# A change to a kernel

A Trainium2 kernel in raw Bass. Each change is traced through the code before it is run; then its result is given, and at the end why.

## The inputs

From the reference program:

~~~python
D_MODEL = 2048
BATCH = 1
SEQ = 256
DEPTH = 2
EXPAND = 2
D_INNER = EXPAND * D_MODEL
PLE_DIM = 256
N_MIXERS = 2
POOL_WINDOWS = (2, 4, 8, 16)
N_POOL_GROUPS = len(POOL_WINDOWS)
POOL_GROUP_DIM = D_INNER // N_POOL_GROUPS
LRU_HEADS = 16
LRU_BLOCK = D_INNER // LRU_HEADS
CONV_WIDTH = 4
LRU_C = 8.0
RMS_EPS = 1e-6
N_POOL_LAYERS = (DEPTH + 1) // 2
N_LRU_LAYERS = DEPTH // 2
MLA_HEADS = 8
MLA_NOPE = 128
MLA_ROPE = 64
MLA_QK = MLA_NOPE + MLA_ROPE
MLA_V = 128
MLA_Q_RANK = 512
MLA_KV_RANK = 512
MLA_WIDTH = MLA_HEADS * MLA_V
ROPE_THETA = 10000.0
Q_BLOCK = 128
SGU_GROUPS = 8
SGU_CHUNK = 128
SGU_WIDTH = 1024
SGU_GROUP_DIM = SGU_WIDTH // SGU_GROUPS
GLA_HEADS = 4
GLA_DK = 128
GLA_DV = 256
GLA_GATE_RANK = 16
GLA_TAU = 16.0
GLA_CHUNK = 128
GLA_WIDTH = GLA_HEADS * GLA_DV
N_BRANCH = 3
BRANCH_WIDTH = 1024
EPS = 1e-6
IN_COLS = sum(IN_SIZES)
IN_SPLITS = tuple(int(c) for c in np.cumsum(IN_SIZES)[:-1])
_drawn_inputs = setup_inputs
def setup_inputs(seed=0):
    out = dict(first_inputs(seed))
    for name, value in second_inputs(seed + 1).items():
        if name != "x":
            out[name + "_2"] = value
    return out
def setup_inputs(seed=0):
    import zlib
    import numpy as np
    out = dict(_drawn_inputs(seed))
    spreads = {}
    factors = {'conv_b': 3.203,
     'lru_ba': 8.0,
     'lru_bx': 8.0,
     'g_ple_in': 3.72,
     'norm_g_2': 8.0,
     'mla_cq_norm_2': 8.0,
     'mla_ckv_norm_2': 8.0,
     'mla_w_uq_2': 3.654,
     'mla_q_norm_2': 8.0,
     'mla_k_norm_2': 8.0,
     'sgu_v_norm_2': 8.0,
     'sgu_b_s_2': 8.0,
     'gla_w_a2_2': 5.455,
     'gla_b_a_2': 8.0,
     'gla_o_norm_2': 8.0}
    for name, (base, spread) in spreads.items():
        noise = np.random.default_rng([zlib.crc32(name.encode()), seed]).standard_normal(out[name].shape)
        drawn = base * np.exp(spread * noise) if base else spread * noise
        out[name] = __import__('jax').numpy.asarray(drawn.astype(out[name].dtype))
    for name, factor in factors.items():
        out[name] = (out[name] * factor).astype(out[name].dtype)
    return out
~~~

## The kernel

This version passes the check below. Parts that the changes do not touch are left out, as marked.

~~~python
from contextlib import ExitStack
import numpy as np
import concourse.bass as bass
from concourse import mybir
P = 128
HALF = P // 2
T = 256
D = 2048
DI = 4096
ND = D // P
NI = DI // P
PLE = 256
NP_ = PLE // P
# ... lines 14 to 27 left out
PAD = 16
TAPS = 4
HEADS = 16
# ... lines 31 to 42 left out
class Product:
    def __init__(self, depth, operand):
        self.depth, self.operand = depth, operand
class Stage:
    def __init__(self, name, products, turns, readers):
        self.name, self.products, self.turns, self.readers = name, products, turns, readers
# ... lines 49 to 54 left out
        self.units = tile // UNIT_TILES
        self.width = len(products)
# ... lines 57 to 60 left out
        self.fed = name in FED
# ... lines 62 to 75 left out
    def link(self, eng, ins):
        ins.then_inc(self.sem, 1)
        self.steps += 1
        eng.wait_ge(self.sem, self.steps)
class Side:
    def __init__(self, *works):
        self.works = [[w, next(w, None)] for w in works]
    def run(self, now):
        for w in self.works:
            while w[1] is not None and w[1] <= now:
                w[1] = next(w[0], None)
    def finished(self):
        return all(w[1] is None for w in self.works)
def wait(eng, sem, value):
    if value > 0:
        eng.wait_ge(sem, value)
# ... lines 92 to 112 left out
def build(nc, weights, x_in, p_in, channels, inv_counts, tables, positions, w_a2, w_s, b_s, x_scratch,
          out):
    with ExitStack() as ctx:
# ... lines 116 to 125 left out
        val = sb("val", [P, 4, T])
# ... lines 127 to 137 left out
        with ExitStack() as temps:
            taps_in = sb("taps_in", [P, 2, PAD + T], F32, temps)
            p_raw = sb("p_raw", [P, NP_, T], F32, temps)
# ... lines 141 to 148 left out
        def place(name, at, shape, dt=F32):
# ... lines 150 to 153 left out
        inner, wide = place("inner", 0, [P, NI, 2 * T], F32R), place("wide", 64, [P, NI, T])
        o_buf, x_buf = wide[:, 0:ND, :], wide[:, ND:NI, :]
# ... lines 156 to 190 left out
        pm = ctx.enter_context(nc.psum_tensor("pm", [P, 3, 2 * T], F32))
        raw_in = [sem(f"raw_in{s}") for s in range(SLOTS)]
        hi_done, lo_done, pe_mark = sem("hi_done"), sem("lo_done"), sem("pe_mark")
        dve_read, act_read = sem("dve_read"), sem("act_read")
        act_ready, res_ready = sem("act_ready"), sem("res_ready")
        pool_done, tile_split = sem("pool_done"), sem("tile_split")
        chan_in, counts_in, consts_ready, x_loaded, x_saved = (
            sem("chan_in"), sem("counts_in"), sem("consts_ready"), sem("x_loaded"), sem("x_saved"))
        x_first = [sem(f"x_first{b}") for b in range(4)]
        p_loaded, p_hi, p_ready = sem("p_loaded"), sem("p_hi"), sem("p_ready")
# ... lines 201 to 211 left out
        turned, turn_read = sem("turned"), sem("turn_read")
# ... lines 213 to 228 left out
        dve_chain, pool_chain = Chain(sem("dve_chain")), Chain(sem("pool_chain"))
        def col(name, m, n=1):
            c = COLUMN[name]
            return chan[:, c + m:c + m + n]
        from_xs = lambda turn, k: xs[:, k, :]
        from_inner = lambda turn, k: inner[:, k, :]
        stages = []
        def stage(name, products, turns, signals, count=None, readers=None):
            s = Stage(name, products, turns, readers or "D" * len(products))
            s.layer = layer
            s.counts = {}
            s.signals, s.count = signals, count or turns * len(products)
            s.n_banks = {"lru": LRU_BANKS, "squared": ALL_BANKS, "plain": ALL_BANKS}.get(name, BANKS)
            s.by_rows = s.fed or name == "squared" and layer == 1
            stages.append(s)
        for layer in range(2):
            if layer == 0:
                stage("window", [Product(ND, from_xs) for _ in range(4)], NI // 4, "p")
                stage("pooled", [Product(8, lambda turn, k: inner[:, turn * 8 + k, :])
# ... lines 248 to 254 stand in the diff
                            for _ in range(4)] + [Product(ND, from_xs) for _ in range(2)]
                stage("lru", lru, HEADS // 4, "t q p", count=NI,
                      readers="AAAADD" * 4)
            stage("squared", [Product(NI, from_inner) for _ in range(4)], ND // 4, "p", readers="AAAA")
            stage("plain", [Product(NP_, lambda turn, k: xs[:, ND - NP_ + k, :]) for _ in range(16)], 1, "",
                  readers="AAAD" * 4)
            stage("gate", [Product(ND, from_xs) for _ in range(4)], ND // 4, "t q p")
            stages[-1].counts = {"t": ND, "q": ND, "p": ND - 1}
        for layer in (2, 3):
            four = lambda: [Product(ND, from_xs) for _ in range(4)]
# ... lines 265 to 283 left out
        COUNTED = {"t": act_ready, "q": res_ready, "p": pool_done}
        unit0 = bank0 = mark0 = 0
        read0 = {"D": 0, "A": 0}
        base = dict.fromkeys(COUNTED, 0)
# ... lines 288 to 330 left out
        READ = {"D": dve_read, "A": act_read}
        def read_of(s, i, j):
            e = s.readers[j]
            return READ[e], i * s.readers.count(e) + (s.read0[e] + s.readers[:j + 1].count(e))
# ... lines 335 to 339 left out
        def occupant(s, i, j):
            n, b = stages.index(s), s.bank(i, j)
            while True:
                j -= 1
                if j < 0:
                    i, j = i - 1, s.width - 1
                if i < 0:
                    n -= 1
                    if n < 0:
                        return None
                    s = stages[n]
# ... lines 351 to 361 stand in the diff
                return [(0, u + 1)]
            return [(i, j) for j, p in enumerate(s.products) if p.last_unit == u]
        def before(s, i, j):
            return (i, j - 1) if j else (i - 1, s.width - 1)
        @block.sync
        def _(sp):
            def load(n, slot):
                if n >= n_units:
                    return
                wait(sp, lo_done, n - SLOTS + 1)
# ... lines 372 to 376 left out
            def store(i, j0, j1):
                s = stages[-1]
                sp.wait_ge(*read_of(s, i, j1 - 1))
                m = slice(i * 4 + j0, i * 4 + j1)
                sp.dma_start(out[:, m, :], x_buf[:, m, :]).then_inc(out_done, 16)
# ... lines 382 to 392 left out
            sp.wait_ge(out_done, 16 * (s.turns + 3))
        @block.tensor
        def _(pe):
            def products(s, i, ready, after, side):
                tile = 0
                for j, p in enumerate(s.products):
                    bank = product_bank(s, i, j)
                    held = occupant(s, i, j)
                    if held is not None:
                        pe.wait_ge(*read_of(*held))
# ... lines 403 to 429 left out
            def mean_square(l, which, source):
                wait(pe, root_ready, norms[l, which])
# ... lines 432 to 435 left out
            def first_turn(s, operand, ready, after_unit):
                for j in range(4):
                    held = occupant(s, 0, j)
                    if held is not None:
                        pe.wait_ge(*read_of(*held))
                width = 8 if s.fed else 4
# ... lines 442 to 460 left out
            def fed_turn(s, f, which):
# ... lines 462 to 465 left out
                first_turn(s, xs, lambda k: pe.wait_ge(xs_ready, f * ND + k + 1), mean_of_x)
            def turn_tiles(c, use, r, source):
                wait(pe, turn_read, (c * 3 + use) * 4 + r - 1)
# ... lines 469 to 472 left out
                ins.then_inc(turned, 1)
            def latent_norms(c):
                yield 16
                pe.wait_ge(pool_done, ends[c + 2, "latent"]["p"])
                mean_square(c + 2, "cq", [acc[:, :]])
                yield 18
                mean_square(c + 2, "ckv", [acc_kv[:, :]])
            def gla_scored(c, n):
# ... lines 481 to 495 left out
                if half:
                    nc.tensor.matmul(pm[:, 1, 3 * P:4 * P], g_d[n % 2][:, 3, 0:P], g_q[:, 3, P:2 * P],
                                     start=True, stop=True)
                    wait(pe, gla_normed, c * G_HEADS + h)
# ... lines 500 to 514 left out
            def gla(c):
                yield -16
                pe.wait_ge(small_in, 16 * (c + 1))
                pe.wait_ge(tables_in, 16)
                pe.wait_ge(*read_end(named[c + 2, "rope_k"]))
                wait(pe, att_done, c * A_HEADS)
                for h in range(G_HEADS):
                    ins = nc.tensor.matmul(pm[:, h // 2, (h % 2) * T:(h % 2 + 1) * T],
                                           wa2[:, h * P:(h + 1) * P], ka, start=True, stop=True)
                ins.then_inc(gla_logit, 1)
                for r in range(4):
                    yield r
                    if r == 0:
                        pe.wait_ge(gla_arg, c + 1)
                        pe.wait_ge(*read_end(named[c + 2, "gv"]))
                    turn_tiles(c, 0, r, v_gla[:, (r % 2) * 4:(r % 2) * 4 + 4, :])
                for n in range(2 * G_HEADS):
                    yield scored_at(n)
                    gla_scored(c, n)
            def gla_results(c):
                for h in range(G_HEADS):
                    yield scored_at(2 * h + 2) - 2
                    gla_output(c, h)
                    yield max(scored_at(2 * h + 2), 20)
                    pe.wait_ge(gla_sq, c * G_HEADS + h + 1)
                    mean_square(c + 2, f"gla{h}", [g_sq[:, 0, :], g_sq[:, 1, :]])
            def spatial_gate(c):
                yield 50
                pe.wait_ge(pool_done, ends[c + 2, "vb"]["p"])
                pe.wait_ge(gla_scores_read, (c + 1) * 2 * G_HEADS)
                for tb in range(2):
                    ins = nc.tensor.matmul(pm[:, 0, tb:tb + 1], acc[:, tb * P:(tb + 1) * P],
                                           mean_d[:, 0:1], start=(tb == 0), stop=(tb == 1),
                                           skip_group_check=True)
                ins.then_inc(sgu_ms, 1)
                for r in range(4):
                    yield 52 + r
                    if r == 0:
                        pe.wait_ge(sgu_var, c + 1)
                    turn_tiles(c, 1, r, s_v[r % 2])
                for g in range(S_GROUPS):
                    q = c * S_GROUPS + g
                    yield 57 + 2 * (g // 2)
                    if g == 0:
                        pe.wait_ge(sgu_w, c + 1)
                        pe.wait_ge(turn_read, c * 12 + 8)
                    if g >= 2:
                        pe.wait_ge(sgu_read, q - 1)
                    for chunk in range(2):
                        ins = nc.tensor.matmul(pm[:, g % 2, chunk * P:(chunk + 1) * P],
                                               s_vt[:, chunk, g * P:(g + 1) * P], w_st[:, g, :],
                                               start=True, stop=True)
                    ins.then_inc(sgu_mix, 1)
            def attention_sums(c, r):
                pe.wait_ge(att_qsq, 4 * c + r + 1)
                half = r % 2
                for tb in range(2):
                    tok = slice(tb * P, (tb + 1) * P)
                    at = tb * 8 + half * 4 if r < 2 else 16 + half * 8 + tb * 4
# ... lines 574 to 583 left out
            def attention_spread(c, r):
# ... lines 585 to 589 left out
                for b in range(8):
                    at = (b % 2) * T + (b // 4) * P
# ... lines 592 to 594 left out
            def attention_scores(c, h):
# ... lines 596 to 602 left out
                for tb in range(2):
                    keys = slice(0, (tb + 1) * P)
                    o_ = pm[:, 0, 0:P] if tb == 0 else pm[:, 0, P:3 * P]
# ... lines 606 to 658 left out
            side = None
            pe.wait_ge(consts_ready, 1)
            feeds = 0
            for n, s in enumerate(stages):
# ... lines 663 to 687 left out
                elif s.name == "gv":
                    side = Side(latent_norms(l - 2), gla(l - 2), gla_results(l - 2), spatial_gate(l - 2),
# ... lines 690 to 702 left out
                if s.name == "mix":
                    assert side.finished()
                    side = None
        @block.scalar
        def _(sc):
# ... lines 708 to 770 left out
            def root(l, which, width=D, eps=eps_col):
                q = norms[l, which]
                sc.wait_ge(ms_ready, q + 1)
                wait(sc, rstd_ready, q)
                nc.scalar.activation(rms[:], ms_bank[:, 0:T], ACT.Sqrt, scale=D / width,
                                     bias=eps).then_inc(root_ready, 1)
# ... lines 777 to 780 left out
            def read_turned(c, use, r, dest, scale=None):
                sc.wait_ge(turned, (c * 3 + use) * 4 + r + 1)
# ... lines 783 to 788 left out
            def latent_norms(c):
                yield 17
                root(c + 2, "cq", RANK)
                yield 19
                root(c + 2, "ckv", RANK)
            def gla_decays(c, n):
# ... lines 795 to 797 left out
                nc.scalar.activation(d, d, ACT.Exp, scale=-1.0).then_inc(gla_decay, 1)
            def gla(c):
                yield -14
                sc.wait_ge(gla_arg, c + 1)
                act_chain.link(sc, nc.scalar.activation(g_e, g_x, ACT.Abs))
                yield -13
                act_chain.link(sc, nc.scalar.activation(g_e, g_e, ACT.Exp, scale=-1.0))
                yield -12
                nc.scalar.activation(g_e, g_e, ACT.Ln, bias=ones_col).then_inc(gla_exp, 1)
                for n in range(2 * G_HEADS):
                    yield scored_at(n) - 4
                    gla_decays(c, n)
            def gla_results(c):
                for r in range(4):
                    yield 1 + r
                    read_turned(c, 0, r, g_v)
                for h in range(G_HEADS):
                    yield scored_at(2 * h + 2) - 1
                    sc.wait_ge(gla_out, c * G_HEADS + h + 1)
                    nc.scalar.activation(g_sq.rearrange("p a b -> p (a b)"), pm[:, 2, :],
                                         ACT.Square).then_inc(gla_sq, 1)
                    yield max(scored_at(2 * h + 2) + 1, 21)
                    root(c + 2, f"gla{h}", 2 * P, eps128_col)
            def spatial_gate(c):
                yield 49
                sc.wait_ge(gla_scores, (c + 1) * 2 * G_HEADS)
                sc.dma_start(w_st[:], w_s[c]).then_inc(sgu_in, 16)
                sc.dma_start(b_st[:], b_s[c]).then_inc(sgu_in, 16)
                for r in range(4):
                    yield 53 + r
                    if r == 0:
                        sc.wait_ge(sgu_rstd, c + 1)
                    read_turned(c, 1, r, s_vt, s_rstd)
            def attention(c):
                for r in range(4):
                    yield 58 + 2 * r
                    if r == 0:
                        sc.wait_ge(*read_end(named[c + 2, "ukv"]))
                    wait(sc, att_qms, 4 * c + r)
# ... lines 837 to 845 left out
                for r in range(2):
                    yield 75 + 2 * r
                    sc.wait_ge(att_spread, 2 * c + r + 1)
                    for b in range(2):
                        at = 4 * r + 2 * b
                        nc.scalar.activation(k_rstd[:, at:at + 2, :].rearrange("p a b -> p (a b)"),
                                             pm[:, b, :], ACT.Copy, scale=float(D)).then_inc(att_krstd, 1)
                for h in range(A_HEADS + 2):
# ... lines 854 to 862 left out
                    if h < A_HEADS:
                        sc.wait_ge(att_max, g + 1)
                        for tb in range(2):
                            span = slice(0, P) if tb == 0 else slice(P, 3 * P)
                            nc.scalar.activation(probs[h % 2][:, span], att_s[h % 2][:, span], ACT.Exp,
                                                 scale=q_scale[:, tb * 8 + h:tb * 8 + h + 1],
                                                 bias=s_bias[:, h % 2, tb:tb + 1],
                                                 accum_out=s_sum[:, h % 2, tb:tb + 1])\
                                .then_inc(att_exp, 1)
            for b in range(4):
                sc.dma_start(x_buf[:, 4 * b:4 * b + 4, :], x_in[:, 4 * b:4 * b + 4, :]).then_inc(x_first[b], 16)
# ... lines 874 to 877 left out
            side = None
            for n, s in enumerate(stages):
                l = s.layer
                if s.fed:
                    if s.name != "gate" and 0 < feeds < 5:
                        root(feeds // 2 - 1, "gate", eps=eps4_col)
                    fed_turn(s, feeds, f"g_pre{l}" if l < 2 and s.name != "gate" else f"g_ple_in{l}" if l < 2 else
                             f"norm_g{l - 2}")
                    feeds += 1
                if s.name == "conv":
                    sc.dma_start(x_scratch, x_buf).then_inc(x_saved, 16)
                if s.name == "pooled":
# ... lines 890 to 899 stand in the diff
                if s.name == "gqk":
                    sc.wait_ge(pe_mark, s.mark0)
                    sc.dma_start(wa2[:], w_a2[l - 2]).then_inc(small_in, 16)
                if s.name == "gv":
                    side = Side(latent_norms(l - 2), gla(l - 2), gla_results(l - 2), spatial_gate(l - 2),
                                attention(l - 2))
                def head(i, h):
                    m = i * 8 + 2 * h
                    t = i * 4 + h
                    for j in range(4):
                        sc.wait_ge(pe_mark, product_end(s, i, 6 * h + j))
                        if j == 0:
                            wait(sc, lru_y, t - 1)
                        nc.scalar.activation(lru_act[h % 2][:, j, :], product_bank(s, i, 6 * h + j), ACT.Tanh, scale=0.5,
                                             bias=half_b[:, j // 2, m + j % 2:m + j % 2 + 1])\
# ... lines 915 to 922 left out
                def head_root(i, h):
# ... lines 924 to 926 left out
                    nc.scalar.activation(m_, m_, ACT.Sqrt, scale=1.0 / 16).then_inc(lru_root, 1)
                def turn(i):
                    for u in range(s.units):
# ... lines 930 to 944 left out
                        for i_, j in events(s, i, u):
# ... lines 946 to 953 left out
                            if s.name == "squared":
                                sc.wait_ge(pe_mark, product_end(s, i_, j))
                                wait(sc, pool_done, m + (s.base["p"] - 3))
                                nc.scalar.activation(o_buf[:, m, :], product_bank(s, i_, j), ACT.Copy,
                                                     scale=col(f"g_post{l}", m))
# ... lines 959 to 964 stand in the diff
                                                     scale=col(("cq_g%d" if m < 4 else "ckv_g%d")
                                                               % (l - 2), m % 4)).then_inc(act_ready, 1)
                            if s.name in ("vb", "ub") and m:
                                gelu_tanh(m - 1)
                            if s.name == "mix" and j % 2 == 0:
                                slot = (j // 2) % 2
# ... lines 971 to 984 stand in the diff
                            nc.scalar.activation(xs[:, ND - NP_:ND, 0:T], p_raw[:], ACT.Copy).then_inc(p_hi, 1)
                        if s.name == "plain" and u == 1:
                            root(l, "out")
                        if s.name == "plain" and u == 2:
# ... lines 989 to 997 left out
                            if i < 3:
                                squares(5, i - 1)
                        if side is not None:
# ... lines 1001 to 1009 stand in the diff
                    nc.scalar.activation(o_buf[:, m, :], gated[:, m, :], ACT.Copy, scale=col(f"g_ple_out{l}", m))\
                        .then_inc(scaled, 1)
                def gelu_tanh(m):
                    sc.wait_ge(inner_ready, gelus * 8 + m + 1)
                    a = act[:, m % 4, :]
# ... lines 1015 to 1023 stand in the diff
                    gelus += 1
                if s.name == "mix":
                    assert side.finished()
                    side = None
        @block.vector
        def _(ve):
# ... lines 1030 to 1044 left out
            def update(f, chunk):
                k0, k1 = CHUNKS[chunk]
                o_ = o_buf[:, k0:k1, :]
                if f in (2, 4):
                    ve.wait_ge(scaled, (f // 2 - 1) * ND + k1)
# ... lines 1050 to 1052 left out
            def lows(f, gain, chunk):
                for k in range(*CHUNKS[chunk]):
                    ve.wait_ge(x_hi, f * ND + k + 1)
# ... lines 1056 to 1127 left out
            def latent_norms(c):
                yield 18
                norm(c + 2, "cq", rstd_r)
                yield 20
                norm(c + 2, "ckv", rstd_kv)
# ... lines 1133 to 1143 left out
            def gla_select(c, n):
                h, half = divmod(n, 2)
                ve.wait_ge(gla_scores, c * 2 * G_HEADS + n + 1)
                if not half:
                    wait(ve, gla_out, c * G_HEADS + h)
# ... lines 1149 to 1166 left out
            def gla(c):
# ... lines 1168 to 1174 left out
                x_, e_ = flat(g_x), flat(g_e)
# ... lines 1176 to 1203 left out
            def gla_results(c):
                for h in range(G_HEADS):
                    yield min(scored_at(2 * h + 3) - 1, 54) if h else 22
                    norm(c + 2, f"gla{h}", g_rstd)
                    for j in range(2):
                        ins = nc.vector.scalar_tensor_tensor(
                            out=g_o[:, 2 * h + j, :], in0=pm[:, 2, j * T:(j + 1) * T],
                            scalar=col(f"o_g{c}", j), in1=g_rstd[:], op0=ALU.mult, op1=ALU.mult)
                    ins.then_inc(gla_normed, 1)
            def spatial_gate(c):
                yield 51
                ve.wait_ge(sgu_ms, c + 1)
                nc.vector.tensor_scalar(s_col, pm[:, 0, 0:2], D / 1024, 4 * EPS, ALU.mult, ALU.add)\
                    .then_inc(sgu_var, 1)
                yield 54
                ve.wait_ge(sgu_in, 32 * (c + 1))
                nc.vector.tensor_tensor(w_st[:], w_st[:], tab[:, None, TABLE["tri"]].broadcast_to(
                    [P, S_GROUPS, P]), ALU.mult).then_inc(sgu_w, 1)
                for g in range(S_GROUPS):
                    yield 58 + 2 * (g // 2)
                    ve.wait_ge(sgu_mix, c * S_GROUPS + g + 1)
                    nc.vector.scalar_tensor_tensor(
                        out=s_mix[:, g, :].rearrange("p (c t) -> p c t", t=P),
                        in0=pm[:, g % 2, 0:T].rearrange("p (c t) -> p c t", t=P),
                        scalar=col(f"v_g{c}", g), in1=b_st[:, g:g + 1, :].broadcast_to([P, 2, P]),
                        op0=ALU.mult, op1=ALU.add).then_inc(sgu_read, 1)
# ... lines 1230 to 1256 left out
            def softmax_end(c, h):
                g, p_, slot = c * A_HEADS + h, probs[h % 2], h % 2
                ve.wait_ge(att_exp, 2 * g + 2)
                link(nc.vector.reciprocal(s_inv[:, slot, :], s_sum[:, slot, :]))
                nc.vector.tensor_scalar(p_[:, 0:P], p_[:, 0:P], s_inv[:, slot, 0:1], None, ALU.mult)
                nc.vector.tensor_scalar(p_[:, P:3 * P], p_[:, P:3 * P], s_inv[:, slot, 1:2], None,
# ... lines 1263 to 1272 stand in the diff
                yield 64
                ve.wait_ge(att_qms, 4 * c + 2)
                nc.vector.tensor_scalar(q_buf[:, 0:8, :], q_buf[:, 0:8, :], col(f"gq_nope{c}", 0),
                                        col(f"gk_nope{c}", 0), ALU.mult, ALU.mult)
                yield 65
                nc.vector.tensor_scalar(x1, x1, col(f"gq_r1{c}", 0), None, ALU.mult)
                link(nc.vector.tensor_scalar(x2, x2, col(f"gq_r2{c}", 0), None, ALU.mult))
# ... lines 1280 to 1345 left out
            def window_split(m):
                a = act[:, m % 4, :]
                ve.wait_ge(pool_done, m + (stages[0].base["p"] + 1))
                link(nc.vector.tensor_copy(inner[:, m, 0:T], a))
                nc.vector.tensor_tensor(inner[:, m, T:2 * T], a, inner[:, m, 0:T].bitcast(F32),
                                        ALU.subtract).then_inc(tile_split, 1)
            feeds = gelus = 0
            side = None
            half_done = []
# ... lines 1355 to 1361 stand in the diff
                        norm(feeds // 2 - 1, "gate", rstd_r)
                    fed_turn(s, feeds, f"g_pre{l}" if l < 2 and s.name != "gate" else f"g_ple_in{l}" if l < 2 else
# ... lines 1364 to 1375 stand in the diff
                    elif s.name == "window":
                        wait(ve, pool_done, m + (s.base["p"] - 3))
                        nc.vector.tensor_tensor(win[:, j % 4, PAD:], product(s, i, j), rstd_x[:],
                                                ALU.mult).then_inc(dve_read, 1)
                    elif s.name == "pooled":
                        nc.vector.tensor_scalar(wide[:, m, :], product(s, i, j), col("pool_b", m),
                                                col("pool_scale", m), ALU.add, ALU.mult)\
                            .then_inc(dve_read, 1)
                    elif s.name in ("silu", "gate", "za", "zc", "zb", "vb", "ub", "latent"):
                        if s.name in ("latent", "vb", "ub"):
                            wait(ve, pool_done if s.name == "latent" else inner_ready,
# ... lines 1387 to 1397 left out
                    elif s.name == "mix":
# ... lines 1399 to 1406 left out
                        ve.wait_ge(act_ready, pair + (s.base["t"] + 1))
                        if branch == 0:
                            wait(ve, pool_done, m + (s.base["p"] - 1))
# ... lines 1410 to 1412 left out
                        if branch:
                            ve.wait_ge(*read_of(s, i, j))
                            ins = nc.vector.tensor_tensor(sum_, sum_, v, ALU.add)
                        if branch == 2:
                            ins.then_inc(res_ready, 1)
                    elif s.name == "wo":
                        nc.vector.scalar_tensor_tensor(
                            out=x_buf[:, m, :], in0=product(s, i, j), scalar=0.5, in1=x_buf[:, m, :],
                            op0=ALU.mult, op1=ALU.add).then_inc(dve_read, 1)
                    elif s.name == "conv":
# ... lines 1423 to 1432 stand in the diff
                                out=o_, in0=x_[:, at:at + T], scalar=col(f"conv_w{tap}", m), in1=o_,
                                op0=ALU.mult, op1=ALU.add)
# ... lines 1435 to 1445 stand in the diff
                            out=latent[:, m, T:2 * T], in0=v,
                            scalar=col(("cq_g%d" if m < 4 else "ckv_g%d") % (l - 2), m % 4),
                            in1=latent[:, m, 0:T].bitcast(F32), op0=ALU.mult, op1=ALU.subtract)\
                            .then_inc(res_ready, 1)
                    elif s.name in ("silu", "za", "zc", "zb"):
                        y = {"silu": wide, "za": q_buf, "zc": g_o, "zb": s_mix}[s.name]
                        ve.wait_ge(act_ready, m + (s.base["t"] + 1))
# ... lines 1453 to 1458 left out
                        nc.vector.scalar_tensor_tensor(out=a, in0=a, scalar=0.5, in1=y[:, m, :],
                                                       op0=ALU.mult, op1=ALU.mult).then_inc(res_ready, 1)
                    elif s.name == "gate":
                        ve.wait_ge(act_ready, m + (s.base["t"] + 1))
                        g_ = gated[:, m, :]
                        nc.vector.scalar_tensor_tensor(out=g_, in0=a, scalar=1.0, in1=g_, op0=ALU.add, op1=ALU.mult)\
                            .then_inc(res_ready, 1)
                        if m == ND - 1:
                            ve.wait_ge(res_ready, s.end["q"])
                            nc.vector.tensor_tensor(val[:, 0, :], g_, g_, ALU.mult).then_inc(sq_last, 1)
                def gelu(m):
                    v, a = val[:, m % 4, :], act[:, m % 4, :]
                    ve.wait_ge(act_ready, m + (s.base["t"] + 1))
# ... lines 1472 to 1482 left out
                    ins.then_inc(res_ready, 1)
                def gates(i, h):
                    t, m = i * 4 + h, i * 8 + 2 * h
                    ve.wait_ge(*read_of(s, i, 6 * h + 1))
# ... lines 1487 to 1498 left out
                def scan(i, h):
                    t, m = i * 4 + h, i * 8 + 2 * h
                    ve.wait_ge(lru_b, t + 1)
                    for j in range(2):
                        ins = nc.vector.tensor_tensor_scan(
                            out=wide[:, m + j, :], data0=lru_a[:, j, :], data1=lru_act[h % 2][:, j, :],
                            initial=0.0, op0=ALU.mult, op1=ALU.add)
                    ins.then_inc(lru_y, 1)
                    ve.wait_ge(lru_y, t + 1)
                def read_z(i, h, j):
                    v = act[:, 2 + j, :]
                    nc.vector.tensor_tensor(v, product(s, i, 6 * h + 4 + j), rstd_x[:], ALU.mult)\
# ... lines 1511 to 1517 stand in the diff
                    nc.vector.tensor_tensor(a, a, wide[:, z, :], ALU.mult).then_inc(res_ready, 1)
                def lru_unit(i, u):
                    h, q = divmod(u, 5)
                    last = None if i == h == 0 else (i, h - 1) if h else (i - 1, 3)
                    if q == 0:
                        if last:
                            scan(*last)
                    elif q == 1:
# ... lines 1526 to 1535 left out
                def turn(i):
                    for u in range(s.units):
# ... lines 1538 to 1540 left out
                        if s.name == "lru":
                            lru_unit(i, u)
                            continue
                        new = events(s, i, u)
                        for i_, j in new:
                            m = i_ * s.width + j
                            first(i_, j)
                            if s.name in ("vb", "ub"):
                                if m >= 2:
# ... lines 1550 to 1562 stand in the diff
                                x_ = xs[:, ND - NP_ + k, :]
                                nc.vector.tensor_tensor(x_[:, T:2 * T], p_raw[:, k, :], x_[:, 0:T].bitcast(F32),
                                                        ALU.subtract).then_inc(p_ready, 1)
                        if s.name == "plain" and u == 1:
                            ve.wait_ge(x_loaded, 16 * (l + 1))
# ... lines 1568 to 1579 left out
                            for c in ((0, 1, 2), (3,), (4,))[i - 1]:
                                lows(5, "norm_g1", c)
                        if side is not None:
                            side.run(at_unit(s, i, u))
# ... lines 1584 to 1593 stand in the diff
                    gelu(6)
                    gelu(7)
                    gelus += 1
                if s.name == "mix":
                    assert side.finished()
                    side = None
        @block.gpsimd
        def _(gp):
            link = lambda ins: pool_chain.link(gp, ins)
            def split(dest, source):
                link(nc.gpsimd.tensor_copy(dest[:, 0:T], source))
                nc.gpsimd.tensor_tensor(dest[:, T:2 * T], source, dest[:, 0:T].bitcast(F32),
                                        ALU.subtract).then_inc(pool_done, 1)
            def gla(c):
                for n in range(2 * G_HEADS):
                    yield scored_at(n) - 3
                    gp.wait_ge(gla_decay, c * 2 * G_HEADS + n + 1)
                    h, half = divmod(n, 2)
                    for t in range(4):
                        m = 1 << (4 * half + t)
                        key, decay_ = (a.rearrange("p (n b m) -> p n b m", b=2, m=m)[:, :, 0, :]
                                       for a in (gqk[:, 4 + h, :], g_d[n % 2][:, t, :]))
                        if t == 0:
                            gp.wait_ge(gla_q, c * 2 * G_HEADS + n + 1)
                        ins = nc.gpsimd.tensor_tensor(decay_, decay_, key, ALU.mult)
                    ins.then_inc(gla_k, 1)
            def spatial_gate(c):
                yield 51
                gp.wait_ge(sgu_var, c + 1)
                nc.gpsimd.tensor_tensor(s_rstd, s_col, power[:, 0:1].broadcast_to([P, 2]), ALU.pow)\
                    .then_inc(sgu_rstd, 1)
            def attention(c):
                for h in range(A_HEADS):
# ... lines 1627 to 1631 left out
                    at = TABLE["sel"].start + h % 4
                    nc.gpsimd.tensor_scalar(qm[h % 2], q_buf[:, 8 + 2 * grp:10 + 2 * grp, :],
                                            tab[:, at:at + 1], None, ALU.mult).then_inc(att_qm, 1)
# ... lines 1635 to 1646 left out
            side = None
            feeds = 0
            for n, s in enumerate(stages):
# ... lines 1650 to 1654 left out
                if s.name == "gv":
                    side = Side(gla(l - 2), spatial_gate(l - 2), attention(l - 2))
# ... lines 1657 to 1660 left out
                if s.name in ("squared", "gate", "latent", "vb"):
# ... lines 1662 to 1664 left out
                    else:
                        wait(gp, ms_ready, norms[l, before_[s.name]])
                    wait(gp, sgu_ms, l - 2)
                    link(nc.gpsimd.memset(acc[:], 0.0))
                def post(i, j, group=None):
                    m = i * (4 if s.name == "mix" else s.width) + j
                    wait(gp, pool_done, m + s.base["p"])
                    if s.name == "window":
                        x_ = win[:, j % 4, :]
                        gp.wait_ge(*read_of(s, i, j))
                        wait(gp, tile_split, m - 3)
# ... lines 1676 to 1684 left out
                        nc.gpsimd.tensor_tensor(act[:, j % 4, :], src[:, PAD:], x_[:, PAD:],
                                                ALU.subtract).then_inc(pool_done, 1)
                    elif s.name in ("silu", "za", "zc", "zb"):
                        gp.wait_ge(res_ready, m + (s.base["q"] + 1))
                        first_tile = {"za": 0, "zb": 8, "zc": 16}.get(s.name)
                        split(inner[:, m, :] if s.name == "silu" else y_abc[:, m + first_tile, :],
                              act[:, j % 4, :])
                    elif s.name == "mix":
                        gp.wait_ge(res_ready, m + (s.base["q"] + 1))
                        split(merged[:, m, :], act[:, 2 + j % 2, :])
                    elif s.name == "latent":
                        gp.wait_ge(*read_of(s, i, j))
                        a, sum_ = val[:, j % 4, :], (acc if m < 4 else acc_kv)[:]
                        link(nc.gpsimd.tensor_tensor(sq[:], a, a, ALU.mult))
                        nc.gpsimd.tensor_tensor(sum_, sum_, sq[:], ALU.add).then_inc(pool_done, 1)
                        gp.wait_ge(pool_done, m + (s.base["p"] + 1))
                    elif s.name == "conv":
                        gp.wait_ge(res_ready, m + (s.base["q"] + 1))
                        split(inner[:, m, :], wide[:, m, :])
                    elif s.name == "squared":
                        gp.wait_ge(*read_of(s, i, j))
                        nc.gpsimd.tensor_tensor(acc[:], acc[:], val[:, j, :], ALU.add).then_inc(pool_done, 1)
                        gp.wait_ge(pool_done, m + (s.base["p"] + 1))
                    elif s.name == "gate" and m < ND - 1:
                        gp.wait_ge(res_ready, m + (s.base["q"] + 1))
                        a = gated[:, m, :]
                        link(nc.gpsimd.tensor_tensor(sq[:], a, a, ALU.mult))
                        nc.gpsimd.tensor_tensor(acc[:], acc[:], sq[:], ALU.add).then_inc(pool_done, 1)
                        gp.wait_ge(pool_done, m + (s.base["p"] + 1))
                def turn(i):
                    if s.name == "lru":
                        for h in range(4):
# ... lines 1717 to 1719 left out
                            gp.wait_ge(*read_of(s, i, 6 * h + 3))
# ... lines 1721 to 1726 left out
                            for j in range(2):
                                z = m + j
                                wait(gp, pool_done, z + s.base["p"])
                                gp.wait_ge(res_ready, z + (s.base["q"] + 1))
# ... lines 1731 to 1775 left out
                if s.name == "mix":
                    assert side.finished()
                    side = None
# ... lines 1779 to 1852 left out
        parts += [tiles(w[:, part[n]]) for n in ("zc", "ub", "zb", "za")]
        gates = tiles(w[:, part["gate"]]).reshape(3, ND, ND, P, P)
# ... lines 1855 to 1901 left out
    scratch = nc.dram_tensor("x_scratch", (P, ND, T), F32, kind="Internal").ap()
# ... lines 1903 to 1907 left out
~~~

## The check

Each version is built for the chip and then run in the instruction-level simulator with its race detector on. The run must end, and the outputs must be finite and agree with the reference within bounds. A version can fail by a data race, a semaphore race, a deadlock, NaN or inf, wrong values, a read of memory that it has not written, or a refusal by the build. The simulator fills memory that was never written with NaN and refuses most reads of bytes that still belong to an earlier tile. The race detector takes semaphore waits and drains, with what follows from them, as order. Queue order serves between TensorE's matmuls and transposes, except in the row-tile case below; on another engine it does not order a compute instruction's write after an earlier compute instruction's read, whatever the distance. It also counts as data races, when nothing orders them, two engines on one PSUM bank and 32-partition quadrant, reads included; two matmuls from different row tiles of one tiling mode into one bank and quadrant; and two Pool instructions in which different Q7 cores both read or both write the same 16 partitions, the cores being counted from each operand's start partition. A wait on an engine's compute instruction covers its earlier compute instructions. Most reads of SBUF or PSUM bytes last written under another tensor's name are refused, padding included.

## Change 1, to the kernel above

~~~diff
--- before.py
+++ after.py
@@ -248,7 +248,7 @@
                                  for _ in range(8)], NI // 8, "")
                 stage("silu", [Product(ND, from_xs) for _ in range(4)], NI // 4, "t q p")
             else:
-                stage("conv", [Product(ND, from_xs) for _ in range(4)], NI // 4, "q p")
+                stage("conv", [Product(ND, from_xs) for _ in range(4)], NI // 4, "t q p")
                 lru = []
                 for h in range(4):
                     lru += [Product(2, lambda turn, k, h=h: inner[:, turn * 8 + 2 * h + k, :])
@@ -351,11 +351,17 @@
                     i, j = s.turns - 1, s.width - 1
                 if s.bank(i, j) == b:
                     return s, i, j
+        def evicted_at(s):
+            at = []
+            for m in range(s.turns * s.width):
+                soonest = at[-1] + (2 if s.name != "gate" and m > 4 and m % 2 else 1) if at else 0
+                at.append(max(soonest, 2 * (m - 8) + 1))
+            return at
         def events(s, i, u):
             if s.name == "gqk":
                 return [divmod(m, 4) for m in range(8)] if i == 1 and u == s.units - 1 else []
-            if s.fed and i < 4:
-                return [] if i < 2 else [divmod(8 * (i - 2) + u, 4)]
+            if s.fed:
+                return [divmod(m, 4) for m, at in enumerate(evicted_at(s)) if at == (i - 2) * s.units + u]
             if s.by_rows and i == 0:
                 return [(0, 0)] if u == s.units - 1 else []
             if s.by_rows and i == 1 and u < 3:
@@ -890,10 +896,6 @@
                     nc.scalar.activation(tiny[:, 1, :], col("lru_L", 0, NI), ACT.Abs).then_inc(decay_e, 1)
                     sc.wait_ge(decay_e, 1)
                     nc.scalar.activation(tiny[:, 0, :], tiny[:, 1, :], ACT.Exp, scale=-1.0).then_inc(decay_e, 1)
-                if s.name == "squared":
-                    sc.wait_ge(res_ready, s.base["q"])
-                    sc.dma_start(x_buf, x_scratch if l else x_in).then_inc(x_loaded, 16)
-                    sc.dma_start(p_raw[:], p_in[l]).then_inc(p_loaded, 16)
                 if s.name == "gqk" and l == 2:
                     sc.dma_start(tab[:], tables).then_inc(tables_in, 16)
                     sc.dma_start(pos_int[:], positions).then_inc(pos_ready, 16)
@@ -959,6 +961,8 @@
                                 nc.scalar.activation(val[:, j, :], product_bank(s, i_, j), ACT.Square)\
                                     .then_inc(act_read, 1)
                                 continue
+                            if s.name == "conv" and m:
+                                last_tap(m - 1)
                             if s.name == "latent":
                                 sc.wait_ge(*read_of(s, i_, j))
                                 nc.scalar.activation(latent[:, m, 0:T], val[:, j % 4, :], ACT.Copy,
@@ -971,14 +975,21 @@
                                 sc.wait_ge(*read_of(s, i_, j))
                                 nc.scalar.activation(act[:, slot, :], val[:, 2 * slot, :], ACT.Tanh,
                                                      scale=0.5).then_inc(act_ready, 1)
-                            if s.name in ("silu", "gate", "za", "zc", "zb"):
+                            if s.name == "gate" and m:
+                                gate_tanh(m - 1)
+                            if s.name == "gate" and m >= 2:
+                                scale_gated(m - 2)
+                            if s.name in ("silu", "za", "zc", "zb"):
                                 sc.wait_ge(*read_of(s, i_, j))
-                                if s.name != "gate":
-                                    wait(sc, pool_done, m + (s.base["p"] - 3))
+                                wait(sc, pool_done, m + (s.base["p"] - 3))
                                 nc.scalar.activation(act[:, j % 4, :], val[:, j % 4, :], ACT.Tanh,
                                                      scale=0.5).then_inc(act_ready, 1)
-                            if s.name == "gate" and m:
-                                scale_gated(m - 1)
+                        if s.name == "squared" and l and i == 0 and u == 0:
+                            tanh_z(HEADS // 4 - 1, 3, 1)
+                        if s.name == "squared" and i == 0 and u == 6:
+                            sc.wait_ge(res_ready, s.base["q"])
+                            sc.dma_start(x_buf, x_scratch if l else x_in).then_inc(x_loaded, 16)
+                            sc.dma_start(p_raw[:], p_in[l]).then_inc(p_loaded, 16)
                         if s.name == "squared" and i == 1 and u == 3:
                             sc.wait_ge(p_loaded, 16 * (l + 1))
                             sc.wait_ge(pe_mark, s.mark0)
@@ -1001,9 +1012,20 @@
                             side.run(at_unit(s, i, u))
                 def tanh_z(i, h, j):
                     z = i * 8 + 2 * h + j
-                    sc.wait_ge(*read_of(s, i, 6 * h + 4 + j))
-                    wait(sc, pool_done, z + (s.base["p"] - 1))
+                    sc.wait_ge(*read_of(named[1, "lru"], i, 6 * h + 4 + j))
+                    wait(sc, pool_done, z + (named[1, "lru"].base["p"] - 1))
                     nc.scalar.activation(act[:, j, :], act[:, 2 + j, :], ACT.Tanh, scale=0.5)\
+                        .then_inc(act_ready, 1)
+                def gate_tanh(m):
+                    sc.wait_ge(*read_of(s, m // 4, m % 4))
+                    nc.scalar.activation(act[:, m % 4, :], val[:, m % 4, :], ACT.Tanh,
+                                         scale=0.5).then_inc(act_ready, 1)
+                def last_tap(m):
+                    sc.wait_ge(*read_of(s, m // 4, m % 4))
+                    if m == ND:
+                        sc.wait_ge(x_saved, 16)
+                    nc.scalar.activation(wide[:, m, :], taps_in[:, m % 2, PAD:], ACT.Identity,
+                                         scale=col(f"conv_w{TAPS - 1}", m), bias=col("conv_b", m))\
                         .then_inc(act_ready, 1)
                 def scale_gated(m):
                     sc.wait_ge(res_ready, m + (s.base["q"] + 1))
@@ -1015,9 +1037,11 @@
                     nc.scalar.activation(a, a, ACT.Tanh, scale=GELU_A).then_inc(act_ready, 1)
                 for i in range(s.turns):
                     turn(i)
-                if s.name == "lru":
-                    tanh_z(s.turns - 1, 3, 1)
+                if s.name == "conv":
+                    last_tap(NI - 1)
                 if s.name == "gate":
+                    gate_tanh(ND - 1)
+                    scale_gated(ND - 2)
                     scale_gated(ND - 1)
                 if s.name in ("vb", "ub"):
                     gelu_tanh(7)
@@ -1263,10 +1287,12 @@
                                         ALU.mult).then_inc(att_probs, 1)
             def attention(c):
                 x1, x2 = q_buf[:, 8:12:2, :], q_buf[:, 9:12:2, :]
-                yield 57
+                yield 56
                 ve.wait_ge(*read_end(named[c + 2, "ukv"]))
+                ve.wait_ge(turned, c * 12 + 8)
                 nc.vector.tensor_tensor(kr_sq[:], ka[:], ka[:], ALU.mult)
                 nc.vector.tensor_tensor(r1[:], x1, x1, ALU.mult)
+                yield 57
                 link(nc.vector.tensor_tensor(r2[:], x2, x2, ALU.mult))
                 nc.vector.tensor_tensor(q_sq[:, 4:6, :], r1[:], r2[:], ALU.add).then_inc(att_rsq, 1)
                 ve.wait_ge(att_rsq, c + 1)
@@ -1355,7 +1381,7 @@
             decay_steps = lru_decay()
             for n, s in enumerate(stages):
                 l = s.layer
-                if n and s.name not in ("pooled", "lru"):
+                if n and s.name not in ("pooled", "lru", "squared", "uq", "ukv"):
                     wait(ve, pool_done, s.base["p"])
                 if s.fed:
                     if s.name != "gate" and 0 < feeds < 5:
@@ -1364,12 +1390,12 @@
                              f"norm_g{l - 2}")
                     feeds += 1
                 if s.name == "gv":
-                    side = Side(latent_norms(l - 2), gla(l - 2), gla_results(l - 2), spatial_gate(l - 2),
+                    side = Side(latent_norms(l - 2), gla_results(l - 2), gla(l - 2), spatial_gate(l - 2),
                                 attention(l - 2))
                 def first(i, j):
                     m = i * s.width + j
-                    if s.name == "conv" and m == ND:
-                        ve.wait_ge(x_saved, 16)
+                    if s.name == "conv" and m >= 2:
+                        ve.wait_ge(res_ready, m + (s.base["q"] - 1))
                     v = val[:, j % 4, :]
                     if s.name == "plain" and s.readers[j] == "D":
                         nc.vector.tensor_copy(gated[:, m, :], product(s, i, j)).then_inc(dve_read, 1)
@@ -1423,10 +1449,14 @@
                         x_ = taps_in[:, j % 2, :]
                         nc.vector.tensor_tensor(x_[:, PAD:], product(s, i, j), rstd_x[:], ALU.mult)\
                             .then_inc(dve_read, 1)
-                        ve.wait_ge(*read_of(s, i, j))
-                        o_ = wide[:, m, :]
-                        link(nc.vector.tensor_scalar(o_, x_[:, PAD:], col(f"conv_w{TAPS - 1}", m),
-                                                     col("conv_b", m), ALU.mult, ALU.add))
+                def second(i, j):
+                    m = i * s.width + j
+                    v, a = val[:, j % 4, :], act[:, j % 4, :]
+                    if s.name == "window":
+                        window_split(m)
+                    elif s.name == "conv":
+                        x_, o_ = taps_in[:, j % 2, :], wide[:, m, :]
+                        ve.wait_ge(act_ready, m + (s.base["t"] + 1))
                         for tap in range(TAPS - 1):
                             at = PAD - (TAPS - 1) + tap
                             ins = nc.vector.scalar_tensor_tensor(
@@ -1435,11 +1465,6 @@
                             if tap < TAPS - 2:
                                 link(ins)
                         ins.then_inc(res_ready, 1)
-                def second(i, j):
-                    m = i * s.width + j
-                    v, a = val[:, j % 4, :], act[:, j % 4, :]
-                    if s.name == "window":
-                        window_split(m)
                     elif s.name == "latent":
                         ve.wait_ge(act_ready, m + (s.base["t"] + 1))
                         nc.vector.scalar_tensor_tensor(
@@ -1511,7 +1536,7 @@
                         .then_inc(dve_read, 1)
                 def finish_z(i, h, j):
                     z = i * 8 + 2 * h + j
-                    ve.wait_ge(act_ready, z + (s.base["t"] + 1))
+                    ve.wait_ge(act_ready, z + (named[1, "lru"].base["t"] + 1))
                     a, v = act[:, j, :], act[:, 2 + j, :]
                     link(nc.vector.scalar_tensor_tensor(out=a, in0=a, scalar=1.0, in1=v,
                                                         op0=ALU.add, op1=ALU.mult))
@@ -1550,13 +1575,18 @@
                                     gelu(m - 2)
                             else:
                                 half_done.append(m)
-                        lag = 2 if s.name == "window" else 1 if new else 0
+                        lag = 3 if s.name == "window" else 1 if new else 0
                         while len(half_done) > lag:
                             second(*divmod(half_done.pop(0), s.width))
                         if s.name == "pooled" and i and u % 4 == 2:
                             next(decay_steps, None)
-                        if s.name == "pooled" and i == 0 and u in (3, 5):
+                        if s.name == "pooled" and i == 0 and u in (1, 3, 5):
                             window_split(window_rest.pop(0))
+                        if s.name == "squared" and l and i == 0 and u == 0:
+                            scan(HEADS // 4 - 1, 3)
+                        if s.name == "squared" and l and i == 0 and u == 1:
+                            finish_z(HEADS // 4 - 1, 3, 0)
+                            finish_z(HEADS // 4 - 1, 3, 1)
                         if s.name == "squared" and i == 1 and u == 3:
                             ve.wait_ge(p_hi, l + 1)
                             for k in range(NP_):
@@ -1584,10 +1614,6 @@
                 window_rest, half_done = half_done, []
                 for i in range(s.turns):
                     turn(i)
-                if s.name == "lru":
-                    scan(s.turns - 1, 3)
-                    finish_z(s.turns - 1, 3, 0)
-                    finish_z(s.turns - 1, 3, 1)
                 while half_done and s.name != "window":
                     second(*divmod(half_done.pop(0), s.width))
                 if s.name in ("vb", "ub"):
~~~

### Trace

1. The diff, in order.
- `conv` gains signal `t`, so `act_ready` bases shift.
- `evicted_at` and `events`: a new eviction order for fed stages.
- ACT `squared`: the x/p loads move from stage start to turn 0, unit 6 (`x_buf`, `p_raw`).
- ACT `conv`: `last_tap` writes `wide[:, m]` from `taps_in`.
- ACT `gate`: `gate_tanh` and `scale_gated` move to lags one and two.
- ACT and DVE: the last `tanh_z`, `scan` and both `finish_z` move into layer 1 `squared`, with bases from `named[1, "lru"]`.
- DVE attention: start 57 becomes 56, with a new wait on `turned`.
- DVE drops the `pool_done` wait at the start of `squared`, `uq`, `ukv`.
- DVE side order: `gla_results` before `gla`.
- DVE `conv` splits into `first` and `second`.
- Window lag 2 becomes 3, with three `window_rest` pops.

2. `evicted_at`. The removed formula `8 * (i - 2) + u` implies 8 units per turn. Conv/window: m=0..4 give 0..4, then m=5→6, 6→7, 7→9, 8→10. The floor is 2(m-8)+1: m=28→41, 29→43, 30→45, 31→47. The last unit is (7-2)*8+7=47, so all 32 fall inside. Gate: m=15→max(15,15)=15, and four turns end at (3-2)*8+7=15. Product 8 takes units 0 and 1 of turn 2, and the floor gives 1, so no eviction precedes its product. Values strictly increase, so at most one event falls in a unit. Can a later eviction block PE? PE waits `read_of(*held)`; DVE reads in m order, so this is likely a stall, not a cycle.

3. Conv slots. `first(m)` for m≥2 waits `res_ready` at base+m-1, which is `second(m-2)` complete. For m=2 that is base+1, after tile 0. `second(m-2)` itself waited `act_ready` base+m-1, that is `last_tap(m-2)`. Both readers of `taps_in[:, m%2]` are therefore finished. Is `second(m-2)` issued before `first(m)`? After `first(m-1)`, lag 1 leaves one entry, so yes. For m=31 the wait is base+30, `second(29)`.

4. Conv handshake. In unit 5 there is no event, lag is 0, and DVE runs `second(4)`, waiting for `last_tap(4)`. ACT issues that at event m=5, unit 6, and it needs only `read_of` tile 4, already done. No cycle. Count: events 1..31 issue taps 0..30, the tail issues 31, in all 32 = turns * products. ACTIVATE computes func(scale*in+bias), and the Trainium skill (ScalarE: Activation LUTs) allows [128,1] scale and bias operands. The first accumulate into `o_` waits `act_ready`, and later taps are linked.

5. `last_tap` writes `wide`, which aliases `o_buf` and `x_buf`. Could ACT overwrite `o_buf[:, 0]` while DVE's `update` reads it? The tap waits on a later DVE eviction, which covers the updates. ACT's own earlier reads of `x_buf` for the high parts are covered through DVE's `ve.wait_ge(x_hi, ...)` before those evictions. The saving DMA reads `x_buf`; `if m == ND: sc.wait_ge(x_saved, 16)` precedes the first write to tile 16, and DVE writes there only after that tap.

6. Gate. Event m: `gate_tanh(m-1)`, then `scale_gated(m-2)`. DVE runs `first(m)`, then `second(m-1)`, which waits for tanh m-1. `scale_gated(m-2)` needs `second(m-2)`, issued after `first(m-1)`. Writing `act[:, m%4]` at tanh m follows `scale_gated(m-2)`, later than the reader of m-4. `first(m)` overwrites `val[:, m%4]` after `second(m-2)` waited for tanh m-2. The tail issues tanh 15, scale 14 and 15: counts are 16 and 16. The `val[:, 0]` square at m=15 follows the wait for tanh 15.

7. Deferred lru tail. ACT `tanh_z(3,3,1)` runs at squared unit 0 with z=31; it waits for lru base+30, the split of z=29 from `act[:, 1]`. DVE runs `scan` at unit 0 and `finish_z` for z=30,31 at unit 1. Squared at layer 1 is by rows, so its first ACT event is at the last unit, after unit 6. At unit 6 `sc.wait_ge(res_ready, s.base["q"])` covers both finishes before the load of `x_buf`. `squared` signals only `p`, so the late `t` and `q` increments stay in sequence.

8. Layer 0 `squared`. Product 0 ends at unit 3 (32 tiles, 8 a unit), before the unit 6 wait. Does ACT write `o_buf[:, 0]` too soon? `wait(sc, pool_done, m + (s.base["p"] - 3))` means silu tile 28 is split, hence DVE finished with `wide[:, 0]`. `x_buf` still loads only after `res_ready` base. `p_loaded` is waited on at turn 1 unit 3, after the load. The load of `x_scratch` follows the `x_saved` wait on the same sequencer.

9. Window. After `first(m)`, lag 3 allows `window_split(m-3)`. `first(m)` needs Pool tile m-4; Pool tile m-4 needs `tile_split` m-7, already issued. For m=31: Pool 31 needs 28 splits, tiles 0..27; after `first(31)` DVE splits 28. Remaining are 29, 30, 31, matching pops at units 1, 3, 5 of an 8-unit turn. Pooled turn 0 uses `inner` tiles 0..7; tiles 29..31 belong to turn 3.

10. Attention at 56. Could `read_end(ukv)` lie later on DVE itself? gv and vb are 16 units each; uq (12 products of 4) and ukv (16 of 4) are 6 and 8 on 8-tile units. The stage list is left out; the old start at 57 rules out 62, and the remaining sums put the end at 46 or earlier. The `turned` value c*12+8 is use 1, r=3, issued by PE at side unit 55, whose inputs are DVE unit 51, Pool unit 51 and ACT unit 55. No dependence on DVE unit 56. `link` on `r2` covers the earlier `r1` before the add.

11. Dropped waits. In `squared` DVE next writes the xs tail after `p_hi`, and ACT issued that after `pe_mark`; `plain` still waits. For `uq` and `ukv` the destinations and stage order are in omitted lines, so whether Pool still reads them cannot be shown. Latent sums are at least covered through PE's wait on latent's `pool_done` before `norm`.

12. Side order. `gla_results` h runs at `scored_at(2h+3) - 1` and needs PE at `max(scored_at(2h+2), 20)` and ACT one unit later. Eight scores finish by about unit 49, so the spacing leaves those earlier. `gla_select` lines are partly omitted; no printed line shows PE relying on a select being covered by `gla_normed`.

13. No certain fault appears. The riskiest access is ACT's new write to `wide[:, m]`; it closes with `sc.wait_ge(*read_of(s, m // 4, m % 4))` and the `x_saved` wait. The remaining risk is the removed Pool wait before `uq`/`ukv` and the swapped side order, a data race if anything. The forecast is a pass.

Verdict before the run: it passes the check (chance of passing: 77 in 100).

### Result

The version passed the check. It also gave the right result on a Trainium2 chip.

## Why change 1 passed

A near version failed with a data race:

~~~text
RaceCondition: Single-core race (core 0)
WRITE(taps_in) without proper synchronization with prior op READ(taps_in) which is DVE instruction #651, but this WRITE is only synchronized with DVE instructions through #650.
[cut]
~~~

From that version to this one:

~~~diff
--- before.py
+++ after.py
@@ -1395,4 +1395,6 @@
                 def first(i, j):
                     m = i * s.width + j
+                    if s.name == "conv" and m >= 2:
+                        ve.wait_ge(res_ready, m + (s.base["q"] - 1))
                     v = val[:, j % 4, :]
                     if s.name == "plain" and s.readers[j] == "D":
~~~

The easiest place to break is the reuse of the two `taps_in` slots after `conv` was split. In the lag-1 stretches DVE issues `first(m-1)`, `second(m-2)`, `first(m)`. The last tap of `second(m-2)` reads `taps_in[:, (m-2) % 2]` and only signals `res_ready`; `link(ins)` runs only while `tap < TAPS - 2`. `first(m)`, which follows, writes that same slot. By the check's rule, queue order on DVE does not order a write after an earlier read.

The near version lacks `ve.wait_ge(res_ready, m + (s.base["q"] - 1))`. Its message fits exactly: the WRITE is ordered through #650, likely the linked middle tap, and not with the READ #651, likely the final tap. With the wait, m - 1 `conv` increments are required, tiles 0 to m-2, so that final tap is complete. ACT's read in `last_tap(m-2)` is covered too, since `second(m-2)` waited on `act_ready` for it.

In the kernel before the change, tile m-1 ran all its taps between the read for tile m-2 and the write for tile m. Its `link` waits covered the older read.

The trace in hindsight. The forecast was right. Step 3 decided it: it derived the wait's value and closed both `taps_in` readers. Step 13 named `wide[:, m]` as riskiest, while the near run failed on `taps_in`.

False words:
- Step 10, "ACT unit 55": the fourth turn of use 1 waits for `turn_read` 12c+6, met by ACT's r=1 read at unit 54.
- Step 11, "In `squared` DVE next writes the xs tail": in layer 1, `scan` and `finish_z` write first, at units 0 and 1.
- Step 12, "`gla_results` h runs at `scored_at(2h+3) - 1`": h=0 runs at 22, and the others are capped at 54.

Steps 10, 11 and 12 rested partly on left-out lines. The result settles the doubts over the dropped `uq`/`ukv` waits and the swapped side order for this version.

To carry over. When a DVE tile's work is split into two lagged halves sharing a rotating buffer, check that the slot's next write waits for the final read of its last use, since the linked instructions that used to stand between them may be gone.
